# A change to a kernel

A Trainium2 kernel in raw Bass. Each change is traced through the code before it is run; then its result is given, and at the end why.

## The inputs

From the reference program:

~~~python
D_MODEL = 1024
BATCH = 1
SEQ = 256
DEPTH = 2
DEC_BATCH = 8
DEC_SEQ = 4
PAST_LEN = 2048
PAGE_SIZE = 128
RET_HEADS = 8
RET_DK = 64
RET_DV = 128
GLA_HEADS = 4
GLA_DK = 128
GLA_DV = 256
GLA_GATE_RANK = 16
GLA_GATE_NORM = 16.0
RWKV_HEADS = 16
RWKV_HD = 64
RWKV_W = RWKV_HEADS * RWKV_HD
RWKV_DECAY_RANK = 64
RWKV_A_RANK = 64
RWKV_GATE_RANK = 128
RWKV_GN_EPS = 64e-5
D_FF = 2816
N_EXPERTS = 8
TOP_K = 2
N_BRANCH = 3
CHUNK = 64
ROPE_BASE = 10000.0
EPS = 1e-6
RET_PROJ = 2 * RET_HEADS * RET_DK + 2 * RET_HEADS * RET_DV
GLA_PROJ = 2 * GLA_HEADS * GLA_DK + 2 * GLA_HEADS * GLA_DV + GLA_GATE_RANK
RWKV_PROJ = 3 * RWKV_W + RWKV_DECAY_RANK + RWKV_A_RANK + RWKV_GATE_RANK
MERGE_COLS = N_BRANCH * D_MODEL
IN_COLS = RET_PROJ + GLA_PROJ + RWKV_PROJ + MERGE_COLS
kernel_name = 'hybrid_retention_rwkv7_gla_decoder_step'
~~~

The reference program's inputs, by name, type and shape:

~~~text
x_prompt: float32 [1, 256, 1024]
x_sample: float32 [8, 4, 1024]
state_ret: float32 [2, 8, 8, 64, 128]
state_gla: float32 [2, 8, 4, 128, 256]
state_rwkv: float32 [2, 8, 16, 64, 64]
state_shift: float32 [2, 8, 3328]
norm_mix: float32 [2, 1024]
norm_ffn: float32 [2, 1024]
w_in: float32 [2, 1024, 12560]
gla_gk_up: float32 [2, 16, 512]
gla_gk_bias: float32 [2, 512]
gla_norm_w: float32 [2, 256]
rwkv_mu: float32 [2, 3328]
rwkv_w0: float32 [2, 1024]
rwkv_w_up: float32 [2, 64, 1024]
rwkv_a0: float32 [2, 1024]
rwkv_a_up: float32 [2, 64, 1024]
rwkv_g_up: float32 [2, 128, 1024]
rwkv_kk_scale: float32 [2, 1024]
rwkv_ka: float32 [2, 1024]
rwkv_rk: float32 [2, 16, 64]
rwkv_ln_w: float32 [2, 1024]
rwkv_ln_b: float32 [2, 1024]
w_branch: float32 [2, 3, 1024, 1024]
w_out: float32 [2, 1024, 1024]
ffn_w1: float32 [1, 1024, 2816]
ffn_w3: float32 [1, 1024, 2816]
ffn_w2: float32 [1, 2816, 1024]
moe_router: float32 [1, 1024, 8]
moe_w1: float32 [1, 8, 1024, 2816]
moe_w3: float32 [1, 8, 1024, 2816]
moe_w2: float32 [1, 8, 2816, 1024]
norm_final: float32 [1024]
~~~

## The kernel

This version passes the check below. Parts that the changes do not touch are left out, as marked.

~~~python
from contextlib import ExitStack, contextmanager
import numpy as np
import concourse.bass as bass
from concourse import mybir
F32 = mybir.dt.float32
U32 = mybir.dt.uint32
U8 = mybir.dt.uint8
ALU = mybir.AluOpType
ACT = mybir.ActivationFunctionType
D = 1024
DEPTH = 2
NP = 256
NB, NT = 8, 4
NS = NB * NT
T = NP + NS
TILE = 128
PAST = 2048
KT = D // 128
# ... lines 19 to 34 left out
RING = 8
WORK = 16032
# ... lines 37 to 57 left out
def constants():
# ... lines 59 to 108 left out
    for k, v in c.items():
        at[k] = (off, v.shape[1])
        off += v.shape[1]
# ... lines 112 to 128 left out
TABLE, TABLE_AT, MASKS = constants()
FRONT = TABLE_AT["headones"][0]
class Signals:
    def __init__(self, nc, phase):
        self.nc, self.phase, self.sems = nc, phase, {}
    def __call__(self, name):
        if name not in self.sems:
            self.sems[name] = self.nc.alloc_semaphore(name=f"{self.phase}_{name}")
        return self.sems[name]
@contextmanager
def phase(nc, name):
    with nc.cleanup_on_exit():
        sig = Signals(nc, name)
        with nc.Block() as block:
            yield block, sig
def rep(ap, axis, n):
    shape = list(ap.shape)
    return ap.unsqueeze(axis).to_broadcast(shape[:axis] + [n] + shape[axis:])
def wide(ap, n):
    return ap.to_broadcast(list(ap.shape[:-1]) + [n])
def build(nc, xT_in, w_mix, w_lora, w_rank, w_gkup, vec_in, vecf_in, router_in, w_ff, s_ret, s_gla, s_rw,
          s_shift, table_in, masks_in, yT_out, ret_p, ret_s, gla_p, gla_s, rw_p, rw_s, shift_out):
    def sb(name, shape, dt=F32):
        return nc.alloc_sbuf_tensor(name, shape, dt)
    xT = sb("xT", [128, KT, T])
    hT = sb("hT", [128, KT, T])
    merged = sb("merged", [128, KT, T])
    proj = sb("proj", [128, 24, T])
    y_ret = sb("y_ret", [128, KT, T])
    y_gla = sb("y_gla", [128, KT, T])
    ring = sb("ring", [128, RING, KT, 128])
    lora_w = sb("lora_w", [128, KT, 272])
    gkup = sb("gkup", [16, 512])
    vec = sb("vec", [128, NV])
    vecf = sb("vecf", [128, KT])
    router = sb("router", [128, KT, NE])
    ctl = sb("ctl", [128, MAXP + 1], U32)
    table = sb("table", [128, TABLE.shape[1]])
    masks = sb("masks", [128, MASKS.shape[1]], U8)
    lora = sb("lora", [128, NLORA, T])
    work = sb("work", [128, WORK])
    psum = nc.alloc_psum_tensor("psum", [128, 8 * 512], F32)
    bank = [psum[:, 512 * i:512 * i + 512] for i in range(8)]
    def cst(name):
        o, n = TABLE_AT[name]
        return table[:, o:o + n]
    ident, ones, headones, eye64 = cst("ident"), cst("ones"), cst("headones"), cst("eye64")
    headmean = cst("headmean")
    eps, tiny, gn_eps = (cst("eps")[:, i:i + 1] for i in range(3))
    def level_mask(s):
        i = LEVELS.index(s)
        return masks[:, 128 * i:128 * i + 128]
    diag_mask = masks[:, 128 * len(LEVELS):128 * (len(LEVELS) + 1)]
    def mask64(s, later_rows=False):
        o = 128 * (len(LEVELS) + 1) + CH * (LEVELS64.index(s) + (len(LEVELS64) if later_rows else 0))
        return masks[:, o:o + CH]
    SAMPLE64 = 128 * (len(LEVELS) + 1) + 2 * CH * len(LEVELS64)
    first_mask = masks[:, SAMPLE64:SAMPLE64 + 3 * CH].rearrange("p (c s) -> p c s", c=3)
    sample_mask = [masks[:, SAMPLE64 + 3 * CH + GT * j:SAMPLE64 + 3 * CH + GT * j + GT] for j in range(5)]
    def bank_pair(a, b):
        return psum[:, :].rearrange("p (k s) -> p k s", s=512)[:, a:b + 1:b - a, :]
    def settle(eng):
        eng.sem_inc(settled, 1)
    def grant(eng, *sems, by=1):
        for sem in sems:
            eng.sem_inc(sem, by)
    class Work:
        def __init__(self, region=None):
            self.at, self.region = 0, work[:, :] if region is None else region
        def __call__(self, *dims):
            n = int(np.prod(dims))
            assert self.at + n <= self.region.shape[1], (self.at, n)
            ap = self.region[:, self.at:self.at + n]
            self.at += n
            if len(dims) == 1:
                return ap
            names = [f"d{i}" for i in range(len(dims))]
            return ap.rearrange(f"p ({' '.join(names)}) -> p {' '.join(names)}", **dict(zip(names, dims)))
    class Between:
        def __init__(self, slabs):
            self.products = self.emit(slabs)
        def emit(self, slabs):
            for wait, s, out, rhs in slabs:
                wait()
                for k in range(KT):
                    mm = nc.tensor.matmul(out, ring[:, s, k, :], rhs[:, k, :], start=(k == 0), stop=(k == KT - 1))
                    if k == KT - 1:
                        mm.then_inc(slab_done, 1)
                    yield
        def __call__(self, n):
            for _ in range(n):
                next(self.products, None)
    settled = nc.alloc_semaphore(name="settled")
    SAMPLE = slice(NP, T)
    masks32 = work[:, 8704:8704 + MASKS.shape[1]].bitcast(U32)
    sqacc = work[:, WORK - T:WORK]
    ROW = 1 + NP + (NT + 1) * NB
    class Kept:
        def __init__(self):
            w = Work()
            self.cum, self.shin, self.shout = w(4, T), w(RW_SLABS, NB), w(RW_SLABS, 1 + NB)
            self.end = w.at
    slab_in = [nc.alloc_semaphore(name=f"slab_in{s}") for s in range(RING)]
    slab_done = nc.alloc_semaphore(name="slab_done")
    def rw_slab(n):
        if n in RW_ORDER[0]:
            return merged[:, 2 + RW_ORDER[0].index(n), :]
        return proj[:, rw_place(n), :]
    y_rw = [rw_slab(KT + j) for j in range(KT)]
    def slabs_before(layer, p):
        return layer * (MIX_SLABS + FF_SLABS) + BASE[p]
    def fills_before(layer, s):
        return layer * (fills(len(STREAM), s) + len(range(s, FF_SLABS, RING)))
    def load_group(sp, p, g):
        n = STREAM[p][1]
        for s in range(n):
            sp.wait_ge(slab_done, g * n + (slabs_before(layer, p) - n + s + 1))
            sp.dma_start(ring[:, s], w_mix[layer, g * n + (BASE[p] + s)]).then_inc(slab_in[s], 16)
    def load_first_group(sp, p, start=0):
        before = STREAM[p - 1][1] if p else 0
        for s in range(start, STREAM[p][1]):
            if p:
                sp.wait_ge(slab_done, slabs_before(layer, p) - before + min(s + 1, before))
            sp.dma_start(ring[:, s], w_mix[layer, BASE[p] + s]).then_inc(slab_in[s], 16)
    def load_next_layer(sp):
        for s in range(RING):
            last_use = max(range(s, FF_SLABS, RING))
            sp.wait_ge(slab_done, slabs_before(layer, len(STREAM)) + last_use + 1)
            sp.dma_start(ring[:, s], w_mix[layer + 1, s]).then_inc(slab_in[s], 16)
    def slab_arrived(pe, p, g, s):
        pe.wait_ge(slab_in[s], (g + (fills_before(layer, s) + fills(p, s) + 1)) * 16)
    def load_ff_slab(sp, e, j, s, done, n=KT):
        sp.wait_ge(slab_done, done)
        sp.dma_start(ring[:, s, 0:n], w_ff[e, j, :, 0:n]).then_inc(slab_in[s], 16)
    def slab_products(pe, s, out, rhs, n=KT, k0=0, last=KT):
        for k in range(n):
            x = rhs[k0 + k] if isinstance(rhs, list) else rhs[:, k0 + k, :]
            mm = nc.tensor.matmul(out, ring[:, s, k, :], x, start=(k0 + k == 0), stop=(k0 + k == last - 1))
        mm.then_inc(slab_done, 1)
    def narrow_products(pe, s, out, rhs, n=KT, k0=0, last=KT):
        for k in range(n):
            for c in range(2):
                mm = nc.tensor.matmul(out[64 * c:64 * c + 64], ring[:, s, k, 64 * c:64 * c + 64], rhs[:, k0 + k, :],
                                      start=(k0 + k == 0), stop=(k0 + k == last - 1))
        mm.then_inc(slab_done, 1)
    def fill_row(row, kept, slab, r, ps):
        tail = row[:, r, 1 + NP:ROW].rearrange("p (b t) -> p b t", t=NT + 1)
        nc.scalar.activation(row[:, r, 1:1 + NP], ps[:, 0:NP], ACT.Copy)
        nc.scalar.activation(tail[:, :, 1:], ps[:, SAMPLE].rearrange("p (b t) -> p b t", t=NT), ACT.Copy)
        nc.scalar.activation(tail[:, :, 0:1], kept.shin[:, slab, :].unsqueeze(2), ACT.Copy)
        nc.scalar.activation(kept.shout[:, slab, 0:1], ps[:, NP - 1:NP], ACT.Copy)
        return nc.scalar.activation(kept.shout[:, slab, 1:1 + NB], ps[:, NP + NT - 1:T:NT], ACT.Copy)
    def mix_row(dve, sig, n, row, step, mu, out):
        nc.vector.tensor_tensor(step[:, 0:ROW - 1], row[:, 0:ROW - 1], row[:, 1:ROW],
                                ALU.subtract).then_inc(sig("step"), 1)
        dve.wait_ge(sig("step"), n + 1)
        nc.vector.scalar_tensor_tensor(out=out[:, 0:NP], in0=step[:, 0:NP], scalar=mu,
                                       in1=row[:, 1:1 + NP], op0=ALU.mult, op1=ALU.add)
        tail = slice(1 + NP, ROW)
        nc.vector.scalar_tensor_tensor(
            out=out[:, SAMPLE].rearrange("p (b t) -> p b t", t=NT),
            in0=step[:, tail].rearrange("p (b t) -> p b t", t=NT + 1)[:, :, 0:NT], scalar=mu,
            in1=row[:, tail].rearrange("p (b t) -> p b t", t=NT + 1)[:, :, 1:],
            op0=ALU.mult, op1=ALU.add).then_inc(sig("mixed"), 1)
# ... lines 293 to 299 stand in the diff
        qd = w(128 + NS)
        vst = w(2, T)
        vtok, vtokS = w(2, 2, 128), w(2, 128)
        ktok, ktokS = w(2, 2, 64), w(2, 64)
        kseq = w(NB, 128)
        att, attS = w(2, 2, 128), w(2, 32)
        mid, fin = w(RET_DV), w(RET_DV)
        st = w(NB, RET_DV)
        o, osq, lnv, rs = w(2, T), w(2, T), w(2, T), w(2, T)
        dmP = cst("dmP").rearrange("p (h i) -> p h i", h=RET_H)
        dmS = cst("dmS").rearrange("p (h i) -> p h i", h=RET_H)
        qdec = cst("qdec").rearrange("p (h i) -> p h i", h=4)
        cdec = cst("cdec").rearrange("p (h i) -> p h i", h=4)
        gate = w(2, T)
        B = bank
        PAIRS = RET_H // 2
        @block.sync
        def _(sp):
            def pair(i, load_next):
                sp.wait_ge(sig("stored"), i * 32 + 32)
                sp.dma_start(st, s_ret[layer, i]).then_inc(sig("state"), 16)
                sp.wait_ge(sig("fin"), i + 1)
                sp.dma_start(ret_p[layer, i], fin).then_inc(sig("stored"), 16)
                sp.wait_ge(sig("stS"), i * 2 + 2)
                sp.dma_start(ret_s[layer, i], st).then_inc(sig("stored"), 16)
                load_next()
            grant(sp, sig("stored"), by=32)
            with sp.Fori(0, PAIRS - 1) as i:
                pair(i, lambda: load_group(sp, S_GLA, i + 1))
            pair(PAIRS - 1, lambda: load_first_group(sp, S_RW))
# ... lines 330 to 335 stand in the diff
                pe.wait_ge(sig("y"), i + 1)
                nc.tensor.matmul(B[0][:, 0:T], cst("swap"), proj[:, i, :], start=True, stop=True)
                nc.tensor.matmul(B[1][:, 0:T], cst("swap"), proj[:, i + 4, :], start=True,
                                 stop=True).then_inc(sig("swapped"), 1)
                gla(KT)
                pe.wait_ge(sig("vst"), i + 1)
                for t in range(2):
                    for h in range(2):
                        nc.tensor.transpose(B[2][:, 256 * t + 128 * h:][:, 0:128], vst[:, h, 128 * t:128 * t + 128], ident)
                for h in range(2):
                    mm = nc.tensor.transpose(B[3][0:NS, 128 * h:128 * h + 128], vst[:, h, SAMPLE], ident)
                mm.then_inc(sig("vT"), 1)
                gla(KT)
                pe.wait_ge(sig("rot"), i + 1)
                for t in range(2):
                    nc.tensor.transpose(B[4][:, 128 * t:128 * t + 128], kr[:, 128 * t:128 * t + 128], ident)
                nc.tensor.transpose(B[4][0:NS, 256:384], kr[:, SAMPLE], ident).then_inc(sig("kT"), 1)
                for h in range(2):
                    for t in range(2):
                        c = slice(128 * t, 128 * t + 128)
                        nc.tensor.matmul(B[h][:, c], heads_of(kr, h)[:, c],
                                         heads_of(qr, h)[:, c], start=True, stop=True)
                for h in range(2):
                    mm = nc.tensor.matmul(B[h][0:NS, SAMPLE], heads_of(kr, h)[:, SAMPLE],
                                          heads_of(qr, h)[:, SAMPLE], start=True, stop=True)
                mm.then_inc(sig("scores"), 1)
                gla(KT)
                pe.wait_ge(sig("ktok"), i + 1)
                pe.wait_ge(sig("vtok"), i + 1)
                for h in range(2):
                    mm = nc.tensor.matmul(heads_of(B[5], h)[:, 0:128], ktok[:, 0, h, :], vtok[:, 0, h, :],
                                          start=True, stop=True)
                mm.then_inc(sig("mid_ps"), 1)
                pe.wait_ge(sig("att"), i + 1)
                pe.wait_ge(sig("qd"), i + 1)
                pe.wait_ge(sig("state"), (i + 1) * 16)
                pe.wait_ge(sig("mid"), i + 1)
                for h in range(2):
                    nc.tensor.matmul(B[h][:, 0:128], vtok[:, 0, h, :], att[:, h, 0, :], start=True, stop=True)
                    nc.tensor.matmul(B[h][:, SAMPLE], vtokS[0:NS, h, :], attS[0:NS, h, :], start=True, stop=False)
                gla(2)
                for b in range(NB):
                    for h in range(2):
                        for c in range(2):
                            nc.tensor.matmul(heads_of(B[h], c)[:, NP + NT * b:NP + NT * b + NT],
                                             heads_of(st, h)[:, b, 64 * c:64 * c + 64],
                                             heads_of(qd, h)[:, 128 + NT * b:128 + NT * b + NT], start=False,
                                             stop=(b == NB - 1))
                gla(2)
                for h in range(2):
                    nc.tensor.matmul(B[h][:, 128:256], vtok[:, 1, h, :], att[:, h, 1, :], start=True, stop=False)
                for h in range(2):
                    mm = nc.tensor.matmul(B[h][:, 128:256], heads_of(mid, h), heads_of(qd, h)[:, 0:128],
                                          start=False, stop=True)
                mm.then_inc(sig("o_ps"), 1)
                gla(4)
                for h in range(2):
                    mm = nc.tensor.matmul(heads_of(B[5], h)[:, 0:128], ktok[:, 1, h, :], vtok[:, 1, h, :],
                                          start=True, stop=True)
                mm.then_inc(sig("fin_ps"), 1)
                pe.wait_ge(sig("kseq"), i + 1)
                for b in range(NB):
                    for h in range(2):
                        mm = nc.tensor.matmul(heads_of(B[3 + b // 4], h)[:, 128 * (b % 4):128 * (b % 4) + 128],
                                              kseq[0:NS, b, 64 * h:64 * h + 64], vtokS[0:NS, h, :],
                                              start=True, stop=True)
                mm.then_inc(sig("stS_ps"), 1)
                gla(KT)
# ... lines 404 to 410 left out
        def _(act):
            grant(act, sig("evac"), by=2)
            with act.Fori(0, PAIRS) as i:
                def evacuate(j):
                    act.wait_ge(slab_done, i * 6 + (slabs_before(layer, S_GLA) + j + 1))
# ... lines 416 to 494 left out
    def gated_linear(nc, block, sig, layer):
# ... lines 496 to 508 left out
        B = bank
# ... lines 510 to 525 left out
        def _(sp):
            def next_slab(i, s):
                if i + 1 < GLA_H:
                    sp.wait_ge(slab_done, i * 6 + (slabs_before(layer, S_RW) + s + 1))
                    sp.dma_start(ring[:, s], w_mix[layer, (i + 1) * 6 + (BASE[S_RW] + s)]).then_inc(slab_in[s], 16)
# ... lines 531 to 547 left out
        def _(pe):
            mm, transpose = nc.tensor.matmul, nc.tensor.transpose
            rw = Between([(lambda n=n: (pe.wait_ge(sig("row"), n + 1), slab_arrived(pe, S_RW, n // 6, n % 6)),
                           n % 6, B[6 + n % 2][:, 0:T], hT) for n in range(GLA_H * 6)])
# ... lines 552 to 639 left out
        def _(act):
# ... lines 641 to 654 left out
            def rw_row(i, j):
                act.wait_ge(slab_done, i * 6 + (slabs_before(layer, S_RW) + j + 1))
# ... lines 657 to 822 left out
    def rwkv(nc, block, sig, layer):
        w = Work()
        r_ = Work(ring[:, 4:8].rearrange("p s k n -> p (s k n)"))
# ... lines 826 to 840 left out
        MT, Sm, Qe, S = w(3, CH), w(3, CH), w(3, CH), w(4, CH)
# ... lines 842 to 850 left out
        P1, P2, W, XX, P3, E = bank[0:6]
        LORA_W, LORA_A, LORA_G = P1, P2, P3
        SIDE_BANK = bank[6], bank[7]
# ... lines 854 to 901 left out
        def _(pe):
# ... lines 903 to 909 left out
            side = Between([(lambda i=i, j=j: side_wait(i, j), j, SIDE_BANK[j % 2][:, 0:T], (hT, hT, y_ret, y_gla)[j])
# ... lines 911 to 1174 left out
        def _(act):
# ... lines 1176 to 1187 left out
            def gates(i):
                act.wait_ge(slab_done, i * 4 + (slabs_before(layer, S_SIDE) + 2))
# ... lines 1190 to 1276 left out
        def _(dve):
# ... lines 1278 to 1370 left out
            def side_gate(i):
                dve.wait_ge(slab_done, i * 4 + (slabs_before(layer, S_SIDE) + 3))
                tt(merged[:, i, :], SIDE_BANK[0][:, 0:T], gate[:, 0, :], ALU.mult).then_inc(sig("side_used"), 1)
            def side_add(i):
                dve.wait_ge(slab_done, i * 4 + (slabs_before(layer, S_SIDE) + 4))
# ... lines 1376 to 1402 left out
                dve.sem_inc(sig("S"), 1)
# ... lines 1404 to 1410 left out
            def norm(i):
                dve.wait_ge(sig("rs"), i + 1)
                then(stt(out=oc, in0=oc, scalar=col(V_LNW, i), in1=rs, op0=ALU.mult, op1=ALU.mult), "yn", i + 1)
                then(stt(out=oc, in0=oc, scalar=col(V_LNB, i), in1=bonus[i % 2], op0=ALU.add, op1=ALU.add), "yb", i + 1)
                tt(y_rw[i], oc, g[i % 2], ALU.mult).then_inc(sig("y"), 1)
            ts(oneka, vec[:, V_KA:V_KA + KT], -1.0, 1.0, ALU.mult, ALU.add)
            for p in range(2):
                nc.vector.memset(ar[p][:, :, T:UP], 0.0)
            for x in (bt, kt):
                nc.vector.memset(x[:, T:UP], 0.0)
            for x in (bk, vs, Pk, AT[:, 4:6]):
                nc.vector.memset(x, 0.0)
            nc.vector.memset(arseq, 0.0)
            copy(Po, rep(eye64[:, GT:2 * GT], 1, 2)).then_inc(sig("padded"), 1)
            dve.wait_ge(sig("padded"), 1)
            then(copy(Pk[:, :, NS:NS + GT], rep(eye64[:, 0:GT], 1, 2)), "padded", 2)
            keys(0)
            cumulate(0)
            new_keys(0)
            bonus_of(0)
            unit_keys(0)
            scale_by_decay(0)
            to_chunk_end(0)
            side_gate(0)
            clear_inverse(0)
            start_inverse(0)
            mask_scores(0)
            side_add(0)
            for i in range(KT):
                more = i + 1 < KT
                if i:
                    centre(i - 1)
                level(i, 0)
                if more:
                    keys(i + 1)
                level(i, 1)
                decayed_states(i)
                if i:
                    norm(i - 1)
                level(i, 2)
                sequence_keys(i)
                if more:
                    cumulate(i + 1)
                level(i, 3)
                if more:
                    new_keys(i + 1)
                level(i, 4)
                if more:
                    bonus_of(i + 1)
                    unit_keys(i + 1)
                    scale_by_decay(i + 1)
                carried(i)
                if more:
                    side_gate(i + 1)
                transfer(i)
                state(i, 1)
                state(i, 2)
                final_state(i)
                if more:
                    to_chunk_end(i + 1)
                    clear_inverse(i + 1)
                sample_states(i)
                if more:
                    start_inverse(i + 1)
                    mask_scores(i + 1)
                    side_add(i + 1)
            centre(KT - 1)
            norm(KT - 1)
    def slab_width(j):
# ... lines 1480 to 1486 stand in the diff
        act1, hid = w(2, T), w(FT, T)
        SUM, OUT, DOWN = bank[7], bank[4:7], bank[4:6]
        dense = layer == 0
        FF0 = slabs_before(layer, len(STREAM))
        @block.sync
        def _(sp):
            load_group(sp, S_RW_OUT, 1)
            load_first_group(sp, S_OUT)
            if dense:
                for j in range(FF_SLABS):
                    load_ff_slab(sp, 0, j, j % RING, FF0 + j - RING + 1, slab_width(j))
                sp.wait_ge(sig("normed"), KT)
                sp.dma_start(vec[:, :], vec_in[layer + 1]).then_inc(sig("next"), 16)
                sp.dma_start(lora_w[:, :, :], w_lora[layer + 1]).then_inc(sig("next"), 16)
                sp.dma_start(gkup[:, :], w_gkup[layer + 1]).then_inc(sig("next"), 16)
                load_next_layer(sp)
                sp.wait_ge(sig("next"), 3 * 16)
            else:
                for j in range(RING):
                    load_ff_slab(sp, 1, j, j, FF0 + j - RING + 1)
        @block.tensor
        def _(pe):
            for n in range(2 * RING):
                m = n // 2
                slab_arrived(pe, S_RW_OUT, n // RING, n % RING)
                if m >= 2:
                    pe.wait_ge(sig("part" if n % 2 else "gate"), m - 1)
                slab_products(pe, n % RING, bank[n % 4][:, 0:T], y_rw if n % 2 else [hT[:, k, :] for k in range(KT)])
            for s in range(RING):
                slab_arrived(pe, S_OUT, 0, s)
                if s >= 3:
                    pe.wait_ge(sig("mixed"), s - 2)
                for k in range(KT):
                    if s == 0:
                        pe.wait_ge(sig("merged"), k + 1)
                    mm = nc.tensor.matmul(OUT[s % 3][:, 0:T], ring[:, s, k, :], merged[:, k, :],
                                          start=(k == 0), stop=(k == KT - 1))
                mm.then_inc(slab_done, 1)
            pe.wait_ge(sig("summed"), KT)
            nc.tensor.matmul(SUM[:, 0:T], ones, sqacc, start=True, stop=True).then_inc(sig("sum"), 1)
            if dense:
                for n in range(UP_SLABS):
                    f = n // 2
                    arrived(pe, n % RING, n // RING)
                    if f >= 2:
                        pe.wait_ge(sig("product" if n % 2 else "silu"), f - 1)
                    for k in range(KT):
                        if n == 0:
                            pe.wait_ge(sig("normed"), k + 1)
                        mm = nc.tensor.matmul(bank[n % 4][:, 0:T], ring[:, n % RING, k, :], hT[:, k, :],
                                              start=(k == 0), stop=(k == KT - 1))
                    mm.then_inc(slab_done, 1)
                for m in range(KT):
                    if m >= 2:
                        pe.wait_ge(sig("mixed"), KT + m - 1)
                    for c in range(3):
                        if m == 0:
                            pe.wait_ge(sig("product"), min(FT, KT * c + KT))
                        j = UP_SLABS + 3 * m + c
                        arrived(pe, j % RING, j // RING)
                        slab_products(pe, j % RING, DOWN[m % 2][:, 0:T], hid, n=6 if c == 2 else KT, k0=KT * c, last=FT)
        @block.scalar
        def _(act):
            ac = nc.scalar.activation
            def square(n):
                act.wait_ge(sig("mixed"), n + 1)
                if n % KT >= 2:
                    act.wait_ge(sig("summed"), n - 1)
                ac(sq[:, n % 2, :], xT[:, n % KT, :], ACT.Square).then_inc(sig("square"), 1)
            for m in range(KT):
                act.wait_ge(slab_done, slabs_before(layer, S_RW_OUT) + 2 * m + 1)
                if m >= 2:
                    act.wait_ge(sig("part"), m - 1)
                ac(gate[:, m % 2, :], bank[2 * m % 4][:, 0:T], ACT.Sigmoid).then_inc(sig("gate"), 1)
            nc.scalar.preload_act_table_set("natural_log_exp_and_others")
            for k in range(KT):
                square(k)
            act.wait_ge(sig("sum"), 1)
            ac(lnv, SUM[:, 0:T], ACT.Ln, scale=1.0 / D, bias=eps).then_inc(sig("lnv"), 1)
            act.wait_ge(sig("lnv"), 1)
            ac(rs, lnv, ACT.Exp, scale=-0.5).then_inc(sig("rs"), 1)
            if dense:
                for f in range(FT):
                    act.wait_ge(slab_done, FF0 + 2 * f + 1)
                    if f >= 2:
                        act.wait_ge(sig("product"), f - 1)
                    ac(act1[:, f % 2, :], bank[2 * f % 4][:, 0:T], ACT.Silu).then_inc(sig("silu"), 1)
                for k in range(KT):
                    square(KT + k)
        @block.vector
        def _(dve):
            tt, stt = nc.vector.tensor_tensor, nc.vector.scalar_tensor_tensor
            def add_slab(n, src):
                tt(xT[:, n % KT, :], xT[:, n % KT, :], src, ALU.add).then_inc(sig("mixed"), 1)
            def add_square(n):
                dve.wait_ge(sig("square"), n + 1)
                if n % KT == 0:
                    nc.vector.tensor_copy(sqacc, sq[:, n % 2, :]).then_inc(sig("summed"), 1)
# ... lines 1585 to 1587 left out
            for m in range(KT):
                n = 2 * m + 1
                dve.wait_ge(slab_done, slabs_before(layer, S_RW_OUT) + n + 1)
                dve.wait_ge(sig("gate"), m + 1)
                tt(part[:, m % 2, :], bank[n % 4][:, 0:T], gate[:, m % 2, :], ALU.mult).then_inc(sig("part"), 1)
                dve.wait_ge(sig("part"), m + 1)
                tt(merged[:, m, :], merged[:, m, :], part[:, m % 2, :], ALU.add).then_inc(sig("merged"), 1)
            for s in range(RING):
                dve.wait_ge(slab_done, slabs_before(layer, S_OUT) + s + 1)
# ... lines 1597 to 1601 left out
            for k in range(KT):
                stt(out=hT[:, k, :], in0=xT[:, k, :], scalar=vec[:, V_FFN + k:V_FFN + k + 1], in1=rs, op0=ALU.mult,
                    op1=ALU.mult).then_inc(sig("normed"), 1)
            if dense:
                for f in range(FT):
                    n = 2 * f + 1
                    dve.wait_ge(slab_done, FF0 + n + 1)
                    dve.wait_ge(sig("silu"), f + 1)
                    tt(hid[:, f, :], bank[n % 4][:, 0:T], act1[:, f % 2, :], ALU.mult).then_inc(sig("product"), 1)
                for m in range(KT):
                    dve.wait_ge(slab_done, FF0 + UP_SLABS + 3 * m + 3)
# ... lines 1613 to 1616 left out
    def project_in(nc, block, sig, layer):
# ... lines 1618 to 1625 left out
        SUM, GK, LORA = bank[7], bank[4], bank[5:7]
        Z = bank[4:8]
        first = layer == 0
        @block.sync
        def _(sp):
# ... lines 1631 to 1640 left out
            if first:
                sp.dma_start(masks32, masks_in).then_inc(sig("masks"), 16)
# ... lines 1643 to 1650 left out
        def _(pe):
# ... lines 1652 to 1658 left out
            for k in range(KT):
                pe.wait_ge(sig("normed"), k + 1)
                last = mm(GK[0:GLA_RANK, 0:T], lora_w[:, k, 256:272], hT[:, k, :], start=(k == 0), stop=(k == KT - 1))
            last.then_inc(sig("gk_ps"), 1)
            for s in range(NLORA):
                for k in range(KT):
                    last = mm(LORA[s][:, 0:T], lora_w[:, k, 128 * s:128 * s + 128], hT[:, k, :],
                              start=(k == 0), stop=(k == KT - 1))
                last.then_inc(sig("lora_ps"), 1)
            for n in range(3 * RING):
                slab_arrived(pe, S_RET, n // RING, n % RING)
                if n >= 4:
                    pe.wait_ge(sig("bank_free"), n - 3)
                slab_products(pe, n % RING, bank[n % 4][:, 0:T], hT)
# ... lines 1673 to 1681 left out
        def _(act):
            ac, cp = nc.scalar.activation, ACT.Copy
            def evacuate(n, func=cp):
                act.wait_ge(slab_done, slabs_before(layer, S_RET) + n + 1)
                ac(proj[:, n, :], bank[n % 4][:, 0:T], func).then_inc(sig("bank_free"), 1)
# ... lines 1687 to 1696 left out
            ac(rs, lnv, ACT.Exp, scale=-0.5).then_inc(sig("rs"), 1)
            act.wait_ge(sig("gk_ps"), 1)
            ac(gk[0:GLA_RANK], GK[0:GLA_RANK, 0:T], cp).then_inc(sig("gk"), 1)
            act.wait_ge(sig("shift"), 16)
            act.wait_ge(sig("zero_col"), 1)
            for s in range(NLORA):
                act.wait_ge(sig("lora_ps"), s + 1)
                fill_row(row, kept, 24 + s, s, LORA[s]).then_inc(sig("row"), 1)
            evacuate(0)
            evacuate(1)
            act.wait_ge(sig("z_ps"), 1)
            for h in range(GLA_H):
                last = ac(z[:, h, :], Z[h][:, 0:T], ACT.Identity, bias=vec[:, V_GKB + h:V_GKB + h + 1])
            last.then_inc(sig("z"), 1)
            evacuate(2)
            evacuate(3)
            act.wait_ge(sig("neg"), 1)
            ac(neg, neg, ACT.Exp).then_inc(sig("ez"), 1)
            evacuate(4)
            act.wait_ge(sig("ez"), 1)
            ac(neg, neg, ACT.Ln, bias=1.0).then_inc(sig("lnz"), 1)
            for n in range(5, 2 * RING):
                evacuate(n)
            for n in range(2 * RING, 3 * RING):
                evacuate(n, ACT.Silu)
            nc.scalar.preload_act_table_set("natural_log_exp_and_others")
        @block.vector
        def _(dve):
            tt, stt, ts = nc.vector.tensor_tensor, nc.vector.scalar_tensor_tensor, nc.vector.tensor_scalar
            def mix(s):
                dve.wait_ge(sig("row"), s + 1)
                mix_row(dve, sig, s, row[:, s], step[:, s], vec[:, V_MU + 24 + s:V_MU + 25 + s], lora[:, s, :])
            nc.vector.memset(row[:, :, 0:1], 0.0).then_inc(sig("zero_col"), 1)
            if first:
                for k in range(KT):
                    dve.wait_ge(sig("square"), k + 1)
                    if k == 0:
                        nc.vector.tensor_copy(sqacc, sq[:, 0, :]).then_inc(sig("added_square"), 1)
                    else:
                        dve.wait_ge(sig("added_square"), k)
                        tt(sqacc, sqacc, sq[:, k % 2, :], ALU.add).then_inc(sig("added_square"), 1)
                    dve.wait_ge(sig("added_square"), k + 1)
                    dve.sem_inc(sig("squares"), 1)
                dve.wait_ge(sig("vec"), 16)
            else:
                dve.sem_inc(sig("squares"), KT)
            dve.wait_ge(sig("rs"), 1)
            for k in range(KT):
                stt(out=hT[:, k, :], in0=xT[:, k, :], scalar=vec[:, V_MIX + k:V_MIX + k + 1], in1=rs, op0=ALU.mult,
                    op1=ALU.mult).then_inc(sig("normed"), 1)
            for s in range(NLORA):
                mix(s)
            dve.wait_ge(sig("z"), 1)
            stt(out=neg, in0=z, scalar=-1.0, in1=z, op0=ALU.mult, op1=ALU.min).then_inc(sig("neg"), 1)
            ts(la, z, 0.0, None, ALU.min).then_inc(sig("minz"), 1)
            dve.wait_ge(sig("minz"), 1)
            dve.wait_ge(sig("lnz"), 1)
            tt(la, la, neg, ALU.subtract).then_inc(sig("ls"), 1)
            dve.wait_ge(sig("ls"), 1)
            ts(la, la, 1.0 / 16.0, None, ALU.mult).then_inc(sig("la"), 1)
            dve.wait_ge(sig("la"), 1)
            if first:
                dve.wait_ge(sig("table"), 16)
            for h in range(GLA_H):
                nc.vector.tensor_tensor_scan(kept.cum[:, h, :], cst("keep"), la[:, h, :], 0.0, ALU.mult, ALU.add)
            if first:
                dve.wait_ge(sig("masks"), 16)
                nc.vector.tensor_copy(masks[:, :], masks32)
# ... lines 1765 to 1778 stand in the diff
                w = Work()
                htok, slot, gate2 = w(3, D), w(2, 3), w(2, 3)
                lg, best = w(3, NE), w(3, NE)
                pick = w(3, NE).bitcast(U32)
                idx, hot, member, pos = w(3, NE), w(2, 3, NE), w(3, NE), w(3, NE)
                ex, den = w(3, 1), w(3, 1)
                count, npass, more, end, first = w(NE), w(NE), w(NE), w(NE), w(NE)
                over = w(3, NE)
                before, ctlf = w(MAXP, NE), w(MAXP + 1)
                @block.tensor
                def _(pe):
                    for i, (a, n) in enumerate(TILES):
                        for k in range(KT):
                            mm = nc.tensor.matmul(bank[0][0:n, NE * i:NE * i + NE], hT[:, k, a:a + n],
                                                  router[:, k, :], start=(k == 0), stop=(k == KT - 1))
                    mm.then_inc(sig("logits"), 1)
                    for i, (a, n) in enumerate(TILES):
                        for k in range(KT):
                            mm = nc.tensor.transpose(bank[2 + 2 * i + k // 4][0:n, 128 * (k % 4):128 * (k % 4) + 128],
                                                     hT[:, k, a:a + n], ident)
                        mm.then_inc(sig("htok_ps"), 1)
                    pe.wait_ge(sig("member"), 1)
                    for i in range(3):
                        for j in range(i + 1):
                            nc.tensor.matmul(bank[1][:, NE * i:NE * i + NE], ones if j < i else cst("strict"),
                                             member[:, j, :], start=(j == 0), stop=(j == i))
                    for j in range(3):
                        mm = nc.tensor.matmul(bank[1][:, 3 * NE:4 * NE], ones, member[:, j, :],
                                              start=(j == 0), stop=(j == 2))
                    mm.then_inc(sig("rank"), 1)
                @block.scalar
                def _(act):
                    for i, (a, n) in enumerate(TILES):
                        act.wait_ge(sig("htok_ps"), i + 1)
                        for b in range(2):
                            ins = nc.scalar.activation(htok[0:n, i, 512 * b:512 * b + 512],
                                                       bank[2 + 2 * i + b][0:n, :], ACT.Copy)
                    ins.then_inc(sig("htok"), 1)
                    act.wait_ge(sig("dif"), 1)
                    nc.scalar.activation(ex, ex, ACT.Exp).then_inc(sig("exp"), 1)
                    act.wait_ge(sig("htok"), 1)
                @block.vector
                def _(dve):
                    tt, ts, stt = nc.vector.tensor_tensor, nc.vector.tensor_scalar, nc.vector.scalar_tensor_tensor
                    def then(ins, name):
                        ins.then_inc(sig(name), 1)
                        dve.wait_ge(sig(name), 1)
                    nc.vector.memset(htok[32:64, 2, :], 0.0)
                    nc.vector.memset(htok[64:128, 2, :], 0.0)
                    then(nc.vector.memset(lg, 0.0), "lg0")
                    dve.wait_ge(sig("logits"), 1)
                    for i, (a, n) in enumerate(TILES):
                        ins = nc.vector.tensor_copy(lg[0:n, i, :], bank[0][0:n, NE * i:NE * i + NE])
                    then(ins, "lg")
                    for i in range(3):
                        ins = nc.vector.max(best[:, i, :], lg[:, i, :])
                    then(ins, "best")
                    for i in range(3):
                        ins = nc.vector.max_index(pick[:, i, :], best[:, i, :], lg[:, i, :])
                    tt(ex, best[:, :, 1:2], best[:, :, 0:1], ALU.subtract).then_inc(sig("dif"), 1)
                    dve.wait_ge(sig("dif"), 1)
                    then(nc.vector.tensor_copy(idx, pick), "idx")
                    for i in range(3):
                        for c in range(2):
                            ins = ts(hot[:, c, i, :], cst("iota8"), idx[:, i, c:c + 1], cst("valid")[:, i:i + 1],
                                     ALU.is_equal, ALU.mult)
                    then(ins, "hot")
                    tt(member, hot[:, 0], hot[:, 1], ALU.add).then_inc(sig("member"), 1)
# ... lines 1847 to 1851 left out
                    nc.vector.tensor_copy(pos, bank[1][:, 0:3 * NE].rearrange("p (i e) -> p i e", i=3))
                    then(nc.vector.tensor_copy(count, bank[1][:, 3 * NE:4 * NE]), "count")
# ... lines 1854 to 1876 left out
            with phase(nc, f"ff{layer}") as (block, sig):
# ... lines 1878 to 1884 left out
                HG, SC, DOWN, OTOK, ADD = bank[0:2], bank[5], bank[4:6], bank[6], bank[7]
# ... lines 1886 to 1892 left out
                def place(p, j):
                    i, done = p
                    return (done * FF_SLABS + j) % RING
                def scatter_of(p):
                    return scatters[:, p[1] % 2, :]
                def arrived_in(pe, p, j, turn=0):
# ... lines 1899 to 1901 left out
                    first = fills_before(layer, s) + fills(len(STREAM), s) + g // RING + 1
# ... lines 1903 to 1905 left out
                def _(sp):
                    for g in range(RING, FIXED_SLABS):
                        p, j = divmod(g, FF_SLABS)
                        load_ff_slab(sp, p + 1, j, g % RING, FF0 + g - RING + 1, slab_width(j))
                    with sp.Fori(0, passes(sp)) as i:
                        e = sp.value_load(ctl[0:1, bass.ds(i, 1)], min_val=0, max_val=NE)
                        for j in range(FF_SLABS):
                            reused = RING - 4 if j < 4 else RING
# ... lines 1914 to 1916 left out
                def _(pe):
# ... lines 1918 to 1936 left out
                    def up(p, n, turn):
                        arrived_in(pe, p, n, turn)
                        pe.wait_ge(sig("w3_free" if n % 2 else "w1_free"),
                                   turn * (RING // 2) + count(p, FT, n // 2 + 1))
                        narrow_products(pe, place(p, n), bank[n % 4][:, 0:CAP], hg)
# ... lines 1942 to 1961 left out
                    def expert(p, before=None):
# ... lines 1963 to 1975 left out
                        with pe.Fori(0, UP_SLABS // RING) as g:
                            for n in range(4, 4 + RING):
# ... lines 1978 to 1995 left out
                def _(act):
# ... lines 1997 to 2006 left out
                    def expert(p, before=None):
# ... lines 2008 to 2012 left out
                        for f in range(FT):
                            act.wait_ge(slab_done, count(p, FF_SLABS, FF0 + 2 * f + 1))
                            act.wait_ge(sig("w3_free"), count(p, FT, f + 1))
                            ac(act1[:, f % 2, :], bank[2 * f % 4][:, 0:CAP], ACT.Silu).then_inc(sig("w1_free"), 1)
                        for m in range(KT):
                            act.wait_ge(slab_done, count(p, FF_SLABS, FF0 + UP_SLABS + 3 * m + 3))
# ... lines 2019 to 2033 left out
                def _(dve):
# ... lines 2035 to 2047 left out
                    def expert(p, before=None):
# ... lines 2049 to 2053 left out
                        for f in range(FT):
                            dve.wait_ge(slab_done, count(p, FF_SLABS, FF0 + 2 * f + 2))
                            dve.wait_ge(sig("w1_free"), count(p, FT, f + 3))
                            tt(hid[:, f, :], bank[(2 * f + 1) % 4][:, 0:CAP], act1[:, f % 2, :],
# ... lines 2058 to 2079 left out
    with phase(nc, "final") as (block, sig):
# ... lines 2081 to 2084 left out
        def _(act):
# ... lines 2086 to 2089 left out
            nc.scalar.activation(lnv, bank[7][:, 0:T], ACT.Ln, scale=1.0 / D, bias=eps).then_inc(sig("lnv"), 1)
# ... lines 2091 to 2093 left out
        def _(pe):
            for k in range(KT):
                pe.wait_ge(sig("square"), k + 1)
                mm = nc.tensor.matmul(bank[7][:, 0:T], ones, sq[:, k, :], start=(k == 0), stop=(k == KT - 1))
            mm.then_inc(sig("sum"), 1)
        @block.vector
        def _(dve):
            dve.wait_ge(sig("rs"), 1)
            for k in range(KT):
                nc.vector.scalar_tensor_tensor(out=hT[:, k, :], in0=xT[:, k, :], scalar=vecf[:, k:k + 1], in1=rs,
                                               op0=ALU.mult, op1=ALU.mult).then_inc(sig("normed"), 1)
        @block.sync
        def _(sp):
            for k in range(0, KT, 2):
                sp.wait_ge(sig("normed"), k + 2)
                sp.dma_start(yT_out[:, k:k + 2, :], hT[:, k:k + 2, :]).then_inc(sig("stored"), 16)
            sp.wait_ge(sig("stored"), 4 * 16)
def kernel(**inputs):
# ... lines 2112 to 2114 left out
    def feat(v):
        return np.swapaxes(v.reshape(v.shape[:-1] + (-1, 128)), -1, -2)
    def slabs(w):
        k, n = w.shape
# ... lines 2119 to 2160 left out
    arrays = {
# ... lines 2162 to 2169 left out
        "table": TABLE, "masks": MASKS,
# ... lines 2171 to 2174 left out
    for k, v in arrays.items():
        args.append(nc.dram_tensor(k, v.shape, mybir.dt.from_np(v.dtype), kind="ExternalInput").ap())
# ... lines 2177 to 2180 left out
    for k, shape in outs.items():
        args.append(nc.dram_tensor(k + "_out", shape, F32, kind="ExternalOutput").ap())
# ... lines 2183 to 2195 left out
~~~

## The check

Each version is built for the chip and then run in the instruction-level simulator with its race detector on. The run must end, and the outputs must be finite and agree with the reference within bounds. A version can fail by a data race, a semaphore race, a deadlock, NaN or inf, wrong values, a read of memory that it has not written, or a refusal by the build. The simulator fills memory that was never written with NaN and refuses most reads of bytes that still belong to an earlier tile.

## Change 1, to the kernel above

~~~diff
--- before.py
+++ after.py
@@ -293,7 +293,7 @@
     def half(ap, h):
         return ap[64 * h:64 * h + 64]
     heads_of = half
-    def retention(nc, block, sig, layer):
+    def retention(nc, block, sig, layer, projected):
         w = Work()
         w.at = Kept().end
         c1, c2, qr, kr = w(2, T), w(2, T), w(T), w(T)
@@ -330,6 +330,7 @@
             sp.wait_ge(sig("stored"), PAIRS * 32 + 32)
         @block.tensor
         def _(pe):
+            pe.wait_ge(projected("bank_free"), 3 * RING)
             with pe.Fori(0, PAIRS) as i:
                 gla = Between([(lambda j=j: (pe.wait_ge(sig("evac"), i * 6 + j + 1), slab_arrived(pe, S_GLA, i, j)),
                                 j, B[6 + j % 2][:, 0:T], hT) for j in range(6)])
@@ -1480,7 +1481,7 @@
         return 6 if j >= UP_SLABS and (j - UP_SLABS) % 3 == 2 else KT
     def arrived(pe, s, g):
         pe.wait_ge(slab_in[s], (fills_before(layer, s) + fills(len(STREAM), s) + 1 + g) * 16)
-    def mix_out(nc, block, sig, layer):
+    def mix_out(nc, block, sig, layer, delta):
         w = Work()
         gate, part, sq = w(2, T), w(2, T), w(2, T)
         lnv, rs = w(T), w(T)
@@ -1765,14 +1766,12 @@
     for layer in range(DEPTH):
         with phase(nc, f"in{layer}") as (block, sig):
             project_in(nc, block, sig, layer)
-        with phase(nc, f"ret{layer}") as (block, sig):
-            retention(nc, block, sig, layer)
+            retention(nc, block, Signals(nc, f"ret{layer}"), layer, sig)
         with phase(nc, f"gla{layer}") as (block, sig):
             gated_linear(nc, block, sig, layer)
         with phase(nc, f"rw{layer}") as (block, sig):
             rwkv(nc, block, sig, layer)
-        with phase(nc, f"mix{layer}") as (block, sig):
-            mix_out(nc, block, sig, layer)
+            mix_out(nc, block, Signals(nc, f"mix{layer}"), layer, sig)
         if layer > 0:
             TILES = ((0, 128), (128, 128), (256, 32))
             with phase(nc, f"route{layer}") as (block, sig):
~~~

### Trace

1. The hunks in order.
 - `retention` gains a parameter `projected`.
 - Its PE body opens with `pe.wait_ge(projected("bank_free"), 3 * RING)`, a wait for 24.
 - `mix_out` gains a parameter `delta`; the hunk changes nothing else there.
 - The layer loop drops the `ret{layer}` and `mix{layer}` phases. Retention shares a Block with `project_in`, and `mix_out` shares one with `rwkv`, each under its own `Signals`. Buffers concerned: `work`, `proj`, `merged`, `y_rw`, banks 0 to 7 and `ring`.

2. What goes with the removed blocks? Each engine now runs straight from the first body into the second. The Trainium skill's overview states that engines have their own instruction streams and meet only through semaphores. Every crossing between engines at the two joints therefore needs a wait.

3. First joint, the new count. `bank_free` is raised once per `evacuate(n)`: 0, 1, 2, 3, 4, then 5 to 15, then 16 to 23. That is 24 increments, and 3 * 8 = 24. PE can reach the wait, because its last product n = 23 needs only bank_free 20. The name resolves to the existing `in0` semaphore through `Signals`. No deadlock here.

4. First joint, what does the wait cover? PE reads `proj[:, 0, :]` and `proj[:, 4, :]` for `swap` and overwrites B[0] and B[1]. ACT has written `proj` and read those banks before the count is 24. The PE crossing closes for `proj` and for the banks ACT evacuates.

5. First joint, SP. `sp.dma_start(st, s_ret[layer, i])` waits on `stored` >= 32, which SP itself grants. With 26 RW slabs `Kept` ends at 1152 + 208 + 234 = 1594. Adding the tiles from `c1` to `fin` (1152 + 576 + 160 + 576 + 768 + 384 + 1024 + 576 + 256 = 5472) puts `st` at 7066 to 8090. Could DVE still be using `la` or `z` there? The layout of `project_in` is left out, so this stays open. `masks32` begins at 8704, beyond `st`.

6. Second joint, who makes the operand? `y_rw[i]` is written by DVE in `norm(i)`: `tt(y_rw[i], oc, g[i % 2], ALU.mult).then_inc(sig("y"), 1)`. The loop runs `norm(i - 1)` in trip i, so trip 1 writes y_rw[0] and trip 7 writes y_rw[6]. After the loop come `centre(KT - 1)` and `norm(KT - 1)`, the last printed DVE work of rwkv, which writes y_rw[7].

7. Who reads it? In `mix_out` PE runs n = 0..15.
 - n = 0: `slab_arrived(pe, S_RW_OUT, 0, 0)`, product of hT into bank[0].
 - n = 1: `slab_arrived(pe, S_RW_OUT, 0, 1)`, m = 0 so no further wait, then eight matmuls over `y_rw[0]` to `y_rw[7]` into bank[1].
 - n = 5: m = 2, waits `part` >= 1, a mix signal.
 - n = 15: m = 7, waits `part` >= 6.

 The n = 1 product precedes any `part`, so later waits do not help it.

8. Does `slab_in[1]` carry the order? It says that weights for slot 1 have landed. `load_group` gates slot 1 on `slab_done` only, which PE raises on products. Neither depends on the `y` of `norm(7)`. An earlier rwkv SP line could have waited on `y`, but it is left out.

9. Does PE itself already stand behind `norm(7)`? `norm` waits for `rs`, then takes three DVE steps. Nothing printed in `side`, whose operands are hT, hT, y_ret, y_gla, consumes y_rw. `delta`, the only name through which mix could reach rwkv's `y`, is never used; old lines cannot use a name that did not exist. The end-of-block synchronisation was the printed order for y_rw[7]. PE can therefore read slab 7 while DVE has yet to write it.

10. Other places at this joint. `mix_out` takes `Work()` from 0, so ACT's `gate` write lands at columns 0 to 575 of memory that rwkv also laid out from 0. For m = 0 and 1 ACT waits on `slab_done` alone, with no order against DVE's `norm(7)`. This is a second exposure of the same kind. DVE's own `merged` updates are in its own queue after `norm(7)`.

11. Forecast: the missing wait on rwkv's `y` before the n = 1 product ranks first, since it holds on any schedule the detector examines. The `work` overlaps at both joints are possible. The slab 7 bytes hold older data rather than unwritten memory, so an unordered write and read of `y_rw[7]` is the expected report.

Verdict before the run: it fails with a data race (chance of passing: 6 in 100).

### Result

The version failed with a data race.

~~~text
RaceCondition: Single-core race (core 0)
WRITE(work) without proper synchronization with prior op READ(work) which is DVE instruction #32, but this WRITE is only synchronized with DVE instructions through #27.
Prior Instruction I-579 : DVE TensorCopy wait:S[in0_masks]>=16 out=[dt.uint8@masks_set:[[2064, 128], [1, 2064]]] in=[dt.uint32@work_set+8704:[[16032, 128], [1, 2064]]] 
Current Instruction I-918 : ACT Activation out=[dt.float32@work_set+10394:[[16032, 128], [1, 576]]] in=[dt.float32@proj_set:R[Activation_tmp_916][[6912, 128], [1, 576]], 0, 1, 0] func=ActivationFunctionType.Copy  update:S[ret0_gate]++1
~~~

## Why change 1 failed

Another version passed the same check. Against the failing version:

~~~diff
--- before.py
+++ after.py
@@ -220,7 +220,7 @@
                 next(self.products, None)
     settled = nc.alloc_semaphore(name="settled")
     SAMPLE = slice(NP, T)
-    masks32 = work[:, 8704:8704 + MASKS.shape[1]].bitcast(U32)
+    masks32 = work[:, 12000:12000 + MASKS.shape[1]].bitcast(U32)
     sqacc = work[:, WORK - T:WORK]
     ROW = 1 + NP + (NT + 1) * NB
     class Kept:
@@ -1512,7 +1512,13 @@
                 slab_arrived(pe, S_RW_OUT, n // RING, n % RING)
                 if m >= 2:
                     pe.wait_ge(sig("part" if n % 2 else "gate"), m - 1)
-                slab_products(pe, n % RING, bank[n % 4][:, 0:T], y_rw if n % 2 else [hT[:, k, :] for k in range(KT)])
+                x = y_rw if n % 2 else [hT[:, k, :] for k in range(KT)]
+                for k in range(KT):
+                    if n == 1:
+                        pe.wait_ge(delta("y"), k + 1)
+                    mm = nc.tensor.matmul(bank[n % 4][:, 0:T], ring[:, n % RING, k, :], x[k], start=(k == 0),
+                                          stop=(k == KT - 1))
+                mm.then_inc(slab_done, 1)
             for s in range(RING):
                 slab_arrived(pe, S_OUT, 0, s)
                 if s >= 3:
~~~

`masks32` is `work` columns 8704 to 10767 (2064 columns), staged by DMA in `project_in`. DVE's last printed work there, in layer 0, is `nc.vector.tensor_copy(masks[:, :], masks32)`.

In `retention` the buffers start at 1594. The tiles up to `fin` take 5472, `st` 1024, and `o, osq, lnv, rs` 4 * 576 = 2304. So `gate` starts at 10394, exactly the address of the message's ACT write. It ends at 10969, so columns 10394 to 10767 (374) belong to both.

Once the bodies share a Block, ACT runs from its evacuations into retention. The added `pe.wait_ge(projected("bank_free"), 3 * RING)` holds PE only, and counts ACT's own increments. The message shows ACT ordered with DVE only through #27, while the copy is #32. The separate phases of the passing kernel had ordered this pair.

Hunk 1 moves the staging to 12000 to 14063, above `gate` and below `sqacc` at 15744. That removes the shared bytes, so it cures this race without a wait.

The rule comes from the code and the message. The Trainium skill's architecture overview says engines run in parallel unless a semaphore joins them, and calls unsynced access a real hazard. On a chip an early ACT write would put gate data into the last masks (not run).

The trace in hindsight. The forecast was right, but by a wrong cause: the reported pair is at the first joint, in `work`, not at `y_rw[7]`. Step 5 decided the miss: "`masks32` begins at 8704, beyond `st`" is true, but the sum stopped at `st` (8090) and left out `o` to `gate`, which run to 10970. Its 1594 and 7066 recount correctly.

Step 11 is false in "is the expected report"; the report names `work`. The gap of steps 6 to 9 is likely real though not run alone: hunk 2 adds `pe.wait_ge(delta("y"), k + 1)`, so the passing version lacks it. Steps 5, 9 and 10 rested partly on left-out lines. Step 5's `la`/`z` doubt drew no report in the passing run. Step 10 went further and stated "This is a second exposure of the same kind" as a fact; the passing version leaves the waits of ACT's mix `gate` write as they were and passed, so that claim is not borne out.

To carry over. When two phases that reuse one scratch region are merged into one Block, compare every engine's last accesses in the first with every buffer of the second, to the end of its layout; a wait added on one engine orders no other that has not waited, directly or through other engines' waits, for a later increment of that engine.
